# A change to a kernel

A Trainium2 kernel in raw Bass. Each change is traced through the code before it is run; then its result is given, and at the end why.

## The inputs

From the reference program:

~~~python
D_MODEL = 1024
BATCH = 1
SEQ = 512
DEPTH = 2
HEAD_DIM = 64
GROUP_HEADS = 4
GROUP_WIDTH = GROUP_HEADS * HEAD_DIM
N_GROUPS = 4
D_MIX = N_GROUPS * GROUP_WIDTH
NSA_HEADS = GROUP_HEADS
GDN_HEADS = GROUP_HEADS
MLSTM_HEADS = GROUP_HEADS
CMP_STRIDE = 16
CMP_BLOCK = 2 * CMP_STRIDE
CMP_HIDDEN = 256
SLC_BLOCK = 64
N_SLC = 16
N_LOCAL_SLC = 2
WINDOW = 512
Q_BLOCK = 128
FORCE = 1e6
N_BUCKETS = 32
MAX_DISTANCE = 128
SC_WIDTH = 3
GDN_CONV = 4
GDN_CHUNK = 64
MLSTM_CHUNK = 64
D_FF = 2816
N_SUBLAYERS = 3
EPS = 1e-6
D_IN = sum(s for _, s in IN_LAYOUT)
D_MIX_2 = D_MODEL
D_SGU = D_MIX_2 // 2
SGU_GROUPS = 4
SGU_GROUP_DIM = D_SGU // SGU_GROUPS
CHUNK = 128
D_ATTN = D_MIX_2 - D_SGU
N_HEADS = 4
HEAD_DIM_2 = D_ATTN // N_HEADS // 2
V_HEAD_DIM = 2 * HEAD_DIM_2
ROT_DIM = HEAD_DIM_2 // 4
ROPE_THETA = 500000.0
CONV_WIDTH = 3
D_IN_2 = 2 * D_SGU + 3 * D_ATTN
_first_inputs = second_inputs
_narrow_inputs = second_inputs
_drawn_inputs = setup_inputs
def setup_inputs(seed=0):
    out = dict(first_inputs(seed))
    for name, value in second_inputs(seed + 1).items():
        if name != "x":
            out[name + "_2"] = value
    return out
def setup_inputs(seed=0):
    import zlib
    import numpy as np
    out = dict(_drawn_inputs(seed))
    spreads = {}
    factors = {'q_norm_g': 8.0,
     'k_norm_g': 8.0,
     'gdn_norm_g': 8.0,
     'mlstm_norm_g': 8.0,
     'mix_norm_g': 2.828,
     'lambda_q1_2': 4.917,
     'lambda_k1_2': 3.483}
    for name, (base, spread) in spreads.items():
        noise = np.random.default_rng([zlib.crc32(name.encode()), seed]).standard_normal(out[name].shape)
        drawn = base * np.exp(spread * noise) if base else spread * noise
        out[name] = jnp.asarray(drawn.astype(out[name].dtype))
    for name, factor in factors.items():
        out[name] = (out[name] * factor).astype(out[name].dtype)
    return out
~~~

## The kernel

This version passes the check below. Parts that the changes do not touch are left out, as marked.

~~~python
from contextlib import ExitStack
import numpy as np
import concourse.bass as bass
from concourse import mybir
F32 = mybir.dt.float32
F32R = mybir.dt.float32r
I32 = mybir.dt.int32
ALU = mybir.AluOpType
ACT = mybir.ActivationFunctionType
AX = mybir.AxisListType
P = 128
T = 512
TT = T // P
D = 1024
KT = D // P
L = 2
FF = 2816
FT = FF // P
KH = FT // 2
EPS = 1e-6
NMOD = 9 * KT
N_NEXT = 3 * KT
# ... lines 23 to 88 left out
K_BE, K_GC, K_A, K_M, NCOL = 12, 16, 20, 24, 28
H = 4
HD = 64
NB = 32
# ... lines 93 to 113 left out
SEAM_W = (2, 0, 1, 2)
# ... lines 115 to 237 left out
X_ID, X_ONE, X_BO, X_CM, X_CMT, X_SA, X_CS, X_SG, X_EPS = 0, P, 2 * P, 3 * P, 4 * P, 5 * P, 5 * P + 4, 5 * P + 32, 5 * P + 33
# ... lines 239 to 246 left out
W2 = T // 2
HALVES = (slice(0, W2), slice(W2, T))
MS_BANK = (6, 5)
# ... lines 250 to 255 stand in the diff
    "h_hi": 48, "h_lo": 48, "mixc_in0": 16, "mixc_in1": 16, "mixc_in2": 16, "mixc_in3": 16, "pm": 28, "cv": 24,
    "conv_silu": 6, "g_sig": 2, "sm_v": 9, "sm_a": 5, "ar_ps": 1, "colp": 1, "b_pool": 6, "b_cv": 6, "b_ss": 1,
    "b_rs": 1, "n_sq": 7, "n_ss": 7, "n_rs": 7, "n_swap": 2, "n_out": 9, "d_nmp": 4, "mr_hl": 2, "ps_hi": 1, "ps_lo": 1, "d_nm": 4, "d_vt": 2, "d_vd": 2,
# ... lines 259 to 268 left out
SECOND_COUNTS = {"w_in0": 704, "w_in1": 704, "w_hi": 88, "w_lo": 88, "w_used": 88, "sil": 22, "g_mul": 22, "g_hi": 22,
    "g_lo": 22, "x_new": 16, "ada_in0": 16, "ada_in1": 16, "mod_set": 1, "pool": 26, "sumsq": 2, "ms": 4,
    "ln": 12, "rstd": 4, "last_sq": 4, "hf": 32, "h_hi": 32, "h_lo": 32, "pm": 20, "conv_silu": 8, "b_pool": 1,
    "b_cv": 3, "b_ss": 1, "b_rs": 1, "n_sq": 4, "n_ss": 4, "n_rs": 4, "n_out": 4, "d_vt": 4, "d_vd": 4,
# ... lines 273 to 279 stand in the diff
    return u // (2 * TT) * 2 + u % 2, u % (2 * TT) // 2
def wt_count(u):
# ... lines 282 to 400 left out
def build(nc, a, out):
    ctx = ExitStack()
    with ctx:
# ... lines 404 to 415 left out
        xT = place("xT", [P, KT, T])
        hH = place("hH", [P, KT, T], F32R)
        hL = place("hL", [P, KT, T], F32R)
# ... lines 419 to 421 left out
        wR = [place(f"wR{i}", [P, KH, P]) for i in range(2)]
# ... lines 423 to 438 left out
        sumsq = place("sumsq", [P, T])
        sqt = place("sqt", [P, T])
        rstd = place("rstd", [P, T])
        xn = place("xn", [P, 2, T])
        hf = place("hf", [P, 2, T])
        o_misc = top[0]
        sil = place("sil", [P, T])
        gf = place("gf", [P, T])
# ... lines 447 to 449 left out
        mod = place("mod", [P, NMOD + N_NEXT])
# ... lines 451 to 453 left out
        cond = place("cond", [P, D])
# ... lines 455 to 459 left out
        tab = place("tab", [NB + 1, H])
# ... lines 461 to 466 left out
        ada0 = [first_rows[c] for c in (0, 1, 2, 3, 4, 0, 1, 5)]
# ... lines 468 to 470 left out
        def pmv(name, tile, shape, dt=F32):
            return place(name, shape, dt, at=o_g + int(tile * TB))
        def htv(name, tile, shape, dt=F32):
            return place(name, shape, dt, at=o_h + int(tile * TB))
        OHR = pmv("ohr", 4, [NB + 1, 640])
        OHF = pmv("ohf", 5.25, [NB + 1, 1056])
# ... lines 477 to 489 left out
        RW = [pmv(f"RW{i}", t, [P, 4 * TT, P]) for i, t in enumerate((34, 38))]
        HB = [[place("hf11", [P, TT, W2], at=o_ex[0]), pmv("hf21", 42, [P, TT, W2])],
# ... lines 492 to 498 stand in the diff
        p1s, u2s = rstd[:, 0:W2], rstd[:, W2:T]
        xvs = place("xvs", [P, 2, W2], at=o_ex[0] + 2 * TB)
# ... lines 501 to 506 left out
        COL = pmv("COL", 33.5, [P, TT, NCOL])
        EM = pmv("EM", 33.75, [P, TT, H])
        EGC = pmv("EGC", 33.78125, [P, TT, H])
        NGC = pmv("NGC", 33.8125, [P, TT, H])
# ... lines 511 to 563 left out
        MX = place("MX", [P, 12], at=o_s + 1088 + 256)
# ... lines 565 to 609 left out
        ident = cst[:, X_ID:X_ID + P]
        ones = cst[:, X_ONE:X_ONE + P]
# ... lines 612 to 618 left out
        bank = [ctx.enter_context(nc.psum_tensor(f"bank{i}", [P, 512], F32)) for i in range(8)]
# ... lines 620 to 625 left out
        S = Names()
# ... lines 627 to 634 left out
        S.const_in = sem("const_in", False)
        S.x_in = sem("x_in", False)
        S.x_turned = sem("x_turned", False)
        S.x_copied = sem("x_copied", False)
        S.tab_in = sem("tab_in", False)
        S.tab_set = sem("tab_set", False)
        S.bias_ps = sem("bias_ps", False)
        S.bias_sb = sem("bias_sb", False)
        S.bias_out = sem("bias_out", False)
        S.skew_in = sem("skew_in", False)
        S.bm_ps = sem("bm_ps", False)
        S.bm_set = sem("bm_set", False)
        S.cb_set = sem("cb_set", False)
        S.fin = sem("fin", False)
        S.stored = sem("stored", False)
        S.pos_in = sem("pos_in", False)
        S.trig_v = sem("trig_v", False)
        S.trig_a = sem("trig_a", False)
        S.flat = sem("flat", False)
        S.cond = sem("cond", False)
        S.sq0 = sem("sq0")
        S.sq0_used = sem("sq0_used", False)
        S.ada0_done = sem("ada0_done", False)
        S.w_in0 = sem("w_in0")
        S.w_in1 = sem("w_in1")
        S.w_hi = sem("w_hi")
        S.w_lo = sem("w_lo")
        S.w_used = sem("w_used")
        S.sil = sem("sil")
        S.g_mul = sem("g_mul")
        S.g_hi = sem("g_hi")
        S.g_lo = sem("g_lo")
        S.x_new = sem("x_new")
        S.x_mid = sem("x_mid")
        S.x_part = sem("x_part")
        S.r_in0 = sem("r_in0")
        S.r_in1 = sem("r_in1")
        S.r_in = [S.r_in0, S.r_in1]
        S.q_sum = sem("q_sum")
        S.q_hi = sem("q_hi")
        S.q_lo = sem("q_lo")
        S.q_p = sem("q_p")
        S.q_c = sem("q_c")
        S.q_v = sem("q_v")
        S.q_s = sem("q_s")
        S.t_s = sem("t_s")
        S.t_hi = sem("t_hi")
        S.t_lo = sem("t_lo")
        S.t_d = sem("t_d")
        S.c_zero = sem("c_zero")
        S.o_used = sem("o_used")
        S.x_half = sem("x_half")
        S.par_in = sem("par_in", False)
        S.ada_in0 = sem("ada_in0")
        S.ada_in1 = sem("ada_in1")
        S.ada_in2 = sem("ada_in2")
        S.ada_in3 = sem("ada_in3")
        S.ada_sum = sem("ada_sum")
        S.ada_done = sem("ada_done")
        S.mod_set = sem("mod_set")
        S.pool = sem("pool")
        S.sumsq = sem("sumsq")
        S.ms = sem("ms")
        S.ln = sem("ln")
        S.rstd = sem("rstd")
        S.last_sq = sem("last_sq")
        S.half_ps = sem("half_ps")
        S.hf = sem("hf")
        S.h_hi = sem("h_hi")
        S.h_lo = sem("h_lo")
        S.mixc_in0 = sem("mixc_in0")
        S.mixc_in1 = sem("mixc_in1")
        S.mixc_in2 = sem("mixc_in2")
        S.mixc_in3 = sem("mixc_in3")
        S.pm = sem("pm")
        S.cv = sem("cv")
        S.conv_silu = sem("conv_silu")
        S.g_sig = sem("g_sig")
        S.sm_v = sem("sm_v")
        S.sm_a = sem("sm_a")
        S.ar_ps = sem("ar_ps")
        S.colp = sem("colp")
        S.b_pool = sem("b_pool")
        S.b_cv = sem("b_cv")
        S.b_ss = sem("b_ss")
        S.b_rs = sem("b_rs")
        S.n_sq = sem("n_sq")
        S.n_ss = sem("n_ss")
        S.n_rs = sem("n_rs")
        S.n_out = sem("n_out")
        S.n_swap = sem("n_swap")
        S.d_nmp = sem("d_nmp")
        S.mr_hl = sem("mr_hl")
        S.ps_hi = sem("ps_hi")
        S.ps_lo = sem("ps_lo")
        S.d_nm = sem("d_nm")
        S.d_vt = sem("d_vt")
        S.d_vd = sem("d_vd")
        S.d_one = sem("d_one")
        S.d_s = sem("d_s")
        S.d_wd = sem("d_wd")
        S.d_wt = sem("d_wt")
        S.d_nd = sem("d_nd")
        S.d_post = sem("d_post")
        S.d_sv = sem("d_sv")
        S.o_sq = sem("o_sq")
        S.o_v = sem("o_v")
        S.o_rs = sem("o_rs")
        S.o_t = sem("o_t")
        S.c_kt = sem("c_kt")
        S.c_v1 = sem("c_v1")
        S.c_vt = sem("c_vt")
        S.c_a = sem("c_a")
        S.c_bp = sem("c_bp")
        S.c_gp = sem("c_gp")
        S.c_grp = sem("c_grp")
        S.c_v2 = sem("c_v2")
        S.c_kk = sem("c_kk")
        S.c_kq = sem("c_kq")
        S.c_qd = sem("c_qd")
        S.c_xt = sem("c_xt")
        S.c_nk = sem("c_nk")
        S.c_z = sem("c_z")
        S.c_zc = sem("c_zc")
        S.c_xz = sem("c_xz")
        S.c_xu = sem("c_xu")
        S.c_zp = sem("c_zp")
        S.c_pu = sem("c_pu")
        S.c_u = sem("c_u")
        S.c_uc = sem("c_uc")
        S.c_w = sem("c_w")
        S.c_wc = sem("c_wc")
        S.c_wp = sem("c_wp")
        S.c_vn = sem("c_vn")
        S.c_o = sem("c_o")
        S.c_od = sem("c_od")
        S.c_sp = sem("c_sp")
        S.c_st = sem("c_st")
        S.a_x2 = sem("a_x2")
        S.a_x2h = sem("a_x2h")
        S.a_x2l = sem("a_x2l")
        S.a_v = sem("a_v")
        S.a_v6 = sem("a_v6")
        S.a_yc = sem("a_yc")
        S.a_exp = sem("a_exp")
        S.a_cmp = sem("a_cmp")
        S.a_cv = sem("a_cv")
        S.a_s = sem("a_s")
        S.a_l = sem("a_l")
        S.a_nm = sem("a_nm")
        S.a_e = sem("a_e")
        S.a_t = sem("a_t")
        S.a_tc = sem("a_tc")
        S.a_pv = sem("a_pv")
        S.a_yv = sem("a_yv")
        S.y_hi = sem("y_hi")
        S.y_lo = sem("y_lo")
        S.w_in = [S.w_in0, S.w_in1]
        S.ws_in = S.ada_in0
# ... lines 794 to 820 left out
        S.f_tap = S.c_z
        S.f_conv = S.c_xu
        S.ada_in = [S.ada_in0, S.ada_in1, S.ada_in2, S.ada_in3]
# ... lines 824 to 831 stand in the diff
        def begin(l):
            nonlocal par
            par = pars[l % 2]
            for s in layer_sems:
                base[s.num] = ADA_START.get(names[s.num], 0) + min(l, L) * FIRST_COUNTS.get(names[s.num], 0) + max(l - L, 0) * SECOND_COUNTS.get(names[s.num], 0)
# ... lines 837 to 842 left out
        def _(sp):
            sp.dma_start(cst[:, :], a["cst"]).then_inc(S.const_in, 16)
            sp.dma_start(xin[:, :, :], a["x"].rearrange("(t p) d -> p t d", p=P)).then_inc(S.x_in, 16)
            sp.dma_start(cond[:, :], bc(a["c"], [P, D])).then_inc(S.const_in, 16)
            sp.wait_ge(S.tab_set, 1)
            sp.dma_start(tab[0:NB, :], a["t5_table"]).then_inc(S.tab_in, 16)
            sp.dma_start(OHR[:, :], a["c_ohr"]).then_inc(S.tab_in, 16)
# ... lines 850 to 862 stand in the diff
            def unit(u, src, tiles, n, first=False):
                if not first:
                    sp.wait_ge(S.w_lo, at(S.w_lo, u - 1))
                sp.dma_start(wR[n][:, 0:tiles, :], src).then_inc(S.w_in[n], 16)
# ... lines 867 to 878 left out
            def columns(c, l, wait=True):
                if wait:
                    sp.wait_ge(S.ada_done, at(S.ada_done, c))
                s, _ = ada_slots(c)
                for j in range(2):
# ... lines 884 to 908 stand in the diff
                    unit(ubase + 2, w13[l, 2], KT, 0)
                    if f:
                        sp.wait_ge(S.c_o, at(S.c_o, TT))
                    pair(f, 0, wq, l)
                    unit(ubase + 3, w13[l, 3], KT, 1)
                    pair(f, 1, wq, l)
                sp.wait_ge(S.h_lo, at(S.h_lo, 2 * KT * (n + 1)))
# ... lines 916 to 1003 left out
        def _(act):
# ... lines 1005 to 1009 left out
            def hi_in(p, tiles):
                act.wait_ge(S.w_in[p % 2], at(S.w_in[p % 2], 16 * ((U_IN + p) // 2 + 1)))
                act.wait_ge(S.w_used, at(S.w_used, U_IN + freed(p) + 1))
                high = (wH[0], wH[1], third[0])[buffer(p)]
# ... lines 1014 to 1035 left out
            def sum_high(f, sub, i):
# ... lines 1037 to 1040 left out
                else:
                    if t == 2:
                        act.wait_ge(S.t_d, at(S.t_d, f + 1))
                    for k in range(TT):
                        c = 3 * sub * KT + TT + k
                        mm = act.activation(tH[t][:, k, :], tF[t][:, k, :], ACT.Identity,
                                            bias=mod[:, c:c + 1] if t == 1 else shd[:, k:k + 1])
# ... lines 1048 to 1070 left out
            def down_high(u, j, half):
                act.wait_ge(S.w_in[j % 2], at(S.w_in[j % 2], 16 * ((u + j) // 2 + 1)))
                raw = wR[j % 2] if j else RW[1]
                high = wH[j % 2] if j < KT - 1 else far[0][:, :, :] if half else tail[0]
                act.activation(high, raw[:, 0:KH, :], ACT.Copy).then_inc(S.w_hi, 1)
            def chunk(f, sub, q0, q1, u, half):
# ... lines 1077 to 1193 left out
            def norm(n, sub, u, xnew, start=False, wide=False):
                for e, c in enumerate(HALVES):
                    if e == 0:
                        last_norm(n, 0)
                    for k in range(KT):
                        act.wait_ge(S.hf, at(S.hf, 2 * KT * n + KT * e + k + 1))
                        act.activation(hH[:, k, c], HB[e][k // TT][:, k % TT, :] if wide else hf[:, k % 2, c], ACT.Identity,
                                       bias=mod[:, 3 * sub * KT + k:3 * sub * KT + k + 1]).then_inc(S.h_hi, 1)
# ... lines 1202 to 1227 left out
            def weights_d(u):
# ... lines 1229 to 1232 left out
                act.activation(WT_[:, u % 2, j * P:(j + 1) * P], WD[:, u % 2, :], ACT.Exp,
                               bias=COL[:, j, K_A + h:K_A + h + 1]).then_inc(S.d_wt, 1)
                if j < TT - 1:
                    act.activation(WT_[:, u % 2, (j + 1) * P:], NM[h][:, (j + 1) * P:], ACT.Exp,
                                   bias=COL[:, j, K_A + h:K_A + h + 1]).then_inc(S.d_wt, 1)
            def softmax_a(n, h):
# ... lines 1239 to 1246 left out
                if n < 2 * TT and h == H - 1:
                    act.wait_ge(S.a_nm, at(S.a_nm, n + 1))
                    w = (i + 1) * P
                    for g in range(H):
                        act.activation(LL[b][:, g, 0:w], LL[b][:, g, 0:w], ACT.Exp,
                                       bias=MX[:, 4 * (b + 1) + g:4 * (b + 1) + g + 1],
# ... lines 1253 to 1322 left out
            def mix_c():
# ... lines 1324 to 1327 left out
                for h in range(H):
                    act.wait_ge(S.c_grp, at(S.c_grp, h + 1))
                    for t in range(TT):
                        act.activation(SEG[h][:, t, :], bank[h][:, t * P:(t + 1) * P], ACT.Exp,
                                       bias=NGC[:, t, h:h + 1]).then_inc(S.c_a, 1)
# ... lines 1333 to 1387 left out
            def early_high(i0):
                for i in (i0, i0 + 1):
                    act.activation(YH[i][:, :], pm[:, Y_EARLY[i], :], ACT.Copy).then_inc(S.y_hi, 1)
            def mix_out():
                for m in range(KT - 1):
# ... lines 1393 to 1397 left out
                    act.activation(late_square(m), xT[:, m, :], ACT.Square).then_inc(S.sq0, 1)
            act.wait_ge(S.const_in, 32)
            act.activation(cond[:, :], cond[:, :], ACT.Silu).then_inc(S.cond, 1)
# ... lines 1401 to 1403 left out
            def first_high(u, tiles=((0, KT, None),)):
                act.wait_ge(S.w_in[u % 2], 16 * (u // 2 + 1))
                for k0, k1, w in tiles:
# ... lines 1407 to 1424 stand in the diff
                act.activation(BROW[:, 512:640], bank[5][0:H, 256:384], ACT.Copy)
                for b, c, w, o in ((4, 0, 512, 0), (7, 512, 512, 0), (5, 1024, 32, 384)):
                    mm = act.activation(CROW[:, c:c + w], bank[b][0:H, o:o + w], ACT.Copy)
                mm.then_inc(S.bias_sb, 1)
            def first_norm():
                for j in range(TT):
# ... lines 1431 to 1460 stand in the diff
                    act.wait_ge(S.bm_ps, h + 1)
                    act.activation(bm[:, h, :], bank[4 + h][:, :], ACT.Copy).then_inc(S.bm_set, 1)
# ... lines 1463 to 1578 left out
            def up2(ubase, next_tiles):
# ... lines 1580 to 1583 left out
                def turn(i, tiles, b=0):
# ... lines 1585 to 1593 left out
                    first = isinstance(i, int) and i == 1
# ... lines 1595 to 1625 left out
            act.wait_ge(S.ms, at(S.ms, 1))
# ... lines 1627 to 1633 left out
        def _(dve):
            dve.memset(tab[:, :], MASKED).then_inc(S.tab_set, 1)
            def dots(w, dst):
                return dve.tensor_tensor_reduce(w, w, cond[:, :], 1.0, 0.0, ALU.mult, ALU.add, dst)
# ... lines 1638 to 1644 stand in the diff
                dve.wait_ge(S.w_hi, at(S.w_hi, u + 1))
                dve.tensor_tensor(third[1][:, 0:tiles, :], wR[0][:, 0:tiles, :], third[0][:, 0:tiles, :].bitcast(F32),
                                  ALU.subtract).then_inc(S.w_lo, 1)
            def lo(u, tiles, n):
                dve.wait_ge(S.w_hi, at(S.w_hi, u + 1))
                dve.tensor_tensor(wL[n][:, 0:tiles, :], wR[n][:, 0:tiles, :], wH[n][:, 0:tiles, :].bitcast(F32),
                                  ALU.subtract).then_inc(S.w_lo, 1)
            def lo_in(p, tiles):
                dve.wait_ge(S.w_hi, at(S.w_hi, U_IN + p + 1))
                high, low = ((wH[0], wL[0]), (wH[1], wL[1]), third)[buffer(p)]
                dve.tensor_tensor(low[:, 0:tiles, :], wR[p % 2][:, 0:tiles, :], high[:, 0:tiles, :].bitcast(F32),
                                  ALU.subtract).then_inc(S.w_lo, 1)
            def dot(c, j):
# ... lines 1658 to 1660 left out
                if j:
                    dve.wait_ge(S.ada_sum, at(S.ada_sum, 2 * c + 2))
                    dve.tensor_copy(mod[:, 2 * KT + 2 * c:2 * KT + 2 * c + 2], acc[:, c % 2, :]).then_inc(S.ada_done, 1)
# ... lines 1664 to 1717 left out
            def down_low(u, j, half):
                dve.wait_ge(S.w_hi, at(S.w_hi, u + j + 1))
                raw = wR[j % 2] if j else RW[1]
                high, low = (wH[j % 2], wL[j % 2]) if j < KT - 1 else [w[:, :, :] for w in far] if half else tail
                dve.tensor_tensor(low, raw[:, 0:KH, :], high.bitcast(F32), ALU.subtract).then_inc(S.w_lo, 1)
            def chunk(f, sub, q0, q1, u, half, c=None):
# ... lines 1724 to 1844 left out
            def lo_seam(u, i):
                dve.wait_ge(S.w_hi, at(S.w_hi, u + i + 1))
                high, low = W3[SEAM_W[i]]
# ... lines 1848 to 1889 left out
            def norm(n, sub, u, last=None, wide=None):
                def full(e, k):
                    return hf[:, k % 2, HALVES[e]] if wide is None else HB[e][k // TT][:, k % TT, :]
                def high(e, k):
# ... lines 1894 to 1896 left out
                def low(e, k):
                    c = HALVES[e]
                    dve.wait_ge(S.h_hi, at(S.h_hi, 2 * KT * n + KT * e + k + 1))
                    dve.scalar_tensor_tensor(hL[:, k, c], full(e, k), mod[:, 3 * sub * KT + k:3 * sub * KT + k + 1],
                                             hH[:, k, c].bitcast(F32), ALU.add, ALU.subtract).then_inc(S.h_lo, 1)
# ... lines 1902 to 2383 left out
            def scaled(s, done):
                dve.scalar_tensor_tensor(modA[:, s * KT:(s + 1) * KT], mod[:, (3 * s + 1) * KT:(3 * s + 2) * KT], 1.0,
                                         col(C_NORM + s * KT, KT), ALU.add, ALU.mult).then_inc(S.mod_set, 1)
                if s == 1:
                    set_gate(s)
                dve.wait_ge(S.mod_set, at(S.mod_set, done + (2 if s == 1 else 1)))
# ... lines 2390 to 2402 stand in the diff
                    dve.wait_ge(S.mod0, 2 * c + 1)
                    dve.scalar_tensor_tensor(modA[:, c:c + 1], mod[:, KT + c:KT + c + 1], 1.0, col(C_NORM + c), ALU.add,
                                             ALU.mult).then_inc(S.mod0, 1)
                def normed(k):
                    if k == 0:
                        dve.wait_ge(S.x_copied, TT)
                        dve.wait_ge(S.rstd, 2)
                    dve.wait_ge(S.mod0, 2 * k + 2)
                    for e, c in enumerate(HALVES):
                        dve.scalar_tensor_tensor(HB[e][k // TT][:, k % TT, :], xT[:, k, c], modA[:, k:k + 1], rstd[:, c],
                                                 ALU.mult, ALU.mult).then_inc(S.hf, 1)
                def normed_low(k):
# ... lines 2415 to 2444 stand in the diff
                dve.tensor_scalar(gate[:, s * KT:(s + 1) * KT], mod[:, (3 * s + 2) * KT:(3 * s + 3) * KT],
                                  1.0 if s == 1 else 0.5, None, ALU.mult).then_inc(S.mod_set, 1)
            def prepare1(l):
                begin(l)
                dve.wait_ge(S.par_in, 16 * (l + 1))
                dve.tensor_tensor(mod[:, 0:2 * KT], mod[:, NMOD:NMOD + 2 * KT], col(C_ADAB, 2 * KT), ALU.add).then_inc(S.mod_set, 1)
# ... lines 2451 to 2590 left out
            def out_low(m):
                dve.wait_ge(S.w_hi, at(S.w_hi, V_OUT + m + 1))
                high, low = W4[OUT2_W[m]]
# ... lines 2594 to 2680 left out
            def up2(ubase, next_tiles):
# ... lines 2682 to 2688 left out
                def turn(i, tiles, b=0):
# ... lines 2690 to 2694 left out
                    first = isinstance(i, int) and i == 1
# ... lines 2696 to 2736 left out
        def _(pool):
# ... lines 2738 to 2824 left out
            def ffn(f, n, ubase, udn, between=None):
# ... lines 2826 to 2850 left out
                pool.wait_ge(S.w_lo, at(S.w_lo, ubase + 4))
                for i in range(4):
                    sums(2, i)
                for q0, q1 in ((2, Q_A - 1), (Q_A, NQ - 1)):
                    if q0 > 2:
                        pool.wait_ge(S.w_lo, at(S.w_lo, udn + KT - 1))
                        for i in range(2):
                            sums(q0, i)
# ... lines 2859 to 2886 stand in the diff
                mix_c()
# ... lines 2888 to 2893 stand in the diff
            def y_square(h):
                pool.wait_ge(S.s_y, at(S.s_y, 4 * h + 4))
                o = YD[:, :, h * P:(h + 1) * P]
                pool.tensor_tensor(YDQ[:, :, h * P:(h + 1) * P], o, o, ALU.mult).then_inc(S.o_sq, 1)
            def y_low(i):
                pool.wait_ge(S.y_hi, at(S.y_hi, i + 1))
                pool.tensor_tensor(YL2[i], pm[:, Y2_TILES[i], :], YH2[i].bitcast(F32), ALU.subtract).then_inc(S.y_lo, 1)
# ... lines 2901 to 2926 left out
        def _(pe):
            pe.wait_ge(S.const_in, 32)
            pe.wait_ge(S.x_in, 16)
            for k in range(KT):
                for t in range(TT):
                    mm = pe.transpose(bank[k][:, t * P:(t + 1) * P], xin[:, t, k * P:(k + 1) * P], ident)
# ... lines 2933 to 2954 stand in the diff
                    pe.matmul(bank[4 + h][:, :], FLIP[:, :], SKEW[:, h, :], start=True, stop=True).then_inc(S.bm_ps, 1)
            def products(o, n, tiles, rH, rL, k0, start, stop, ready=None):
                for k in range(tiles):
# ... lines 2958 to 2964 left out
            def open_three(u, n, late=False, ss=True):
                def part(j, e, k):
                    wh, wl = W3[SEAM_W[j]]
                    c = HALVES[e]
                    o = bank[j][:, c]
                    pe.matmul(o, wh[:, k, :], hH[:, k, c], start=k == 0, stop=False)
                    pe.matmul(o, wl[:, k, :], hH[:, k, c], start=False, stop=False)
                    mm = pe.matmul(o, wh[:, k, :], hL[:, k, c], start=False, stop=k == KT - 1)
                    if e and k == KT - 1:
                        mm.then_inc(S.w_used, 1)
                pe.wait_ge(S.w_lo, at(S.w_lo, u + 2))
                for e in range(2):
                    for k in range(KT):
                        pe.wait_ge(S.h_lo, at(S.h_lo, 2 * KT * n + KT * e + k + 1))
# ... lines 2979 to 2982 left out
                    if e == 0:
                        pe.wait_ge(S.w_lo, at(S.w_lo, u + 3))
                    for k in range(KT):
                        part(2, e, k)
            def first_four():
                def part(u, k):
                    wh, wl = FIRST_W[u] if u < 3 else next(w for k0, k1, w in fourth if k0 <= k < k1)
                    j = k if u < 3 else next(k - k0 for k0, k1, w in fourth if k0 <= k < k1)
                    o = bank[u][:, :]
                    pe.matmul(o, wh[:, j, :], hH[:, k, :], start=k == 0, stop=False)
                    pe.matmul(o, wl[:, j, :], hH[:, k, :], start=False, stop=False)
                    mm = pe.matmul(o, wh[:, j, :], hL[:, k, :], start=False, stop=k == KT - 1)
                    if k == KT - 1:
# ... lines 2996 to 3008 stand in the diff
                    if k >= 2:
                        part(2, k)
                    if k == 4:
                        pe.wait_ge(S.w_lo, 4)
# ... lines 3013 to 3082 left out
            def rows(o, w, k0, k1, c=slice(0, T)):
                wh, wl = w
                for k in range(k0, k1):
                    pe.matmul(o, wh[:, k, :], gHc[:, k, c], start=k == 0, stop=False)
# ... lines 3087 to 3093 stand in the diff
                        classical(f, Q_A + 1, j)
# ... lines 3095 to 3100 stand in the diff
                    with pe.Fori(0, 2) as j:
                        strassen(f, 4, j)
                        classical(f, 5, j)
                    strassen(f, Q_A - 1, 0)
                g = FT * f + NC * half
                if half:
                    pe.wait_ge(S.x_mid, at(S.x_mid, KT * f + KT))
                pe.wait_ge(S.w_lo, at(S.w_lo, u + 1))
                pe.wait_ge(S.g_lo, at(S.g_lo, g + NC - 1))
                rows(bank[2][:, :], (wH[0], wL[0]), 0, NC - 1)
                pe.wait_ge(S.g_lo, at(S.g_lo, g + NC))
                rows(bank[2][:, :], (wH[0], wL[0]), NC - 1, NC).then_inc(S.w_used, 1)
                def tile(m, n):
                    pe.wait_ge(S.w_lo, at(S.w_lo, u + m + 1))
                    if not isinstance(m, int) or m > 1:
                        pe.wait_ge(xdone, at(xdone, xbase + m - 1))
                    rows(bank[2 + n][:, :], (wH[n], wL[n]), 0, NC).then_inc(S.w_used, 1)
                tile(1, 1)
                tile(2, 0)
                with pe.Fori(0, 2) as j:
                    tile(2 * j + 3, 1)
                    tile(2 * j + 4, 0)
                pe.wait_ge(S.w_lo, at(S.w_lo, u + KT))
                pe.wait_ge(xdone, at(xdone, xbase + KT - 2))
                if not half:
                    rows(bank[3][:, :], tail, 0, NC).then_inc(S.w_used, 1)
                    return
                rows(bank[3][:, LO], far, 0, NC, LO).then_inc(S.half_ps, 1)
                rows(bank[5][:, HH], far, 0, 5, HH)
                ss()
                rows(bank[5][:, HH], far, 5, NC, HH).then_inc(S.w_used, 1)
# ... lines 3132 to 3144 stand in the diff
                    for n in range(2):
                        pe.wait_ge(S.w_lo, at(S.w_lo, ubase + 2 * m + n + 1))
                        if isinstance(m, int) and m == 0:
                            pe.wait_ge(S.g_lo, at(S.g_lo, gdone - (0 if n else KH)))
                        if n == 0 and later(at(S.x_new, xbase + m - 1)):
                            pe.wait_ge(S.x_new, at(S.x_new, xbase + m - 1))
                        products(bank[b][:, :], n, KH, gH, gL, n * KH, n == 0, n == 1)
                def last(m, b):
                    def part(n, k, e):
                        r, c = n * KH + k, HALVES[e]
                        o = bank[b + 2 * e][:, c]
                        pe.matmul(o, wH[n][:, k, :], gH[:, r, c], start=r == 0, stop=False)
                        pe.matmul(o, wL[n][:, k, :], gH[:, r, c], start=False, stop=False)
                        return pe.matmul(o, wH[n][:, k, :], gL[:, r, c], start=False, stop=r == FT - 1)
                    pe.wait_ge(S.w_lo, at(S.w_lo, ubase + 2 * m + 1))
                    pe.wait_ge(S.x_new, at(S.x_new, xbase + m - 1))
# ... lines 3161 to 3777 left out
            def out2():
                def rows(m, i0, i1, c=slice(0, T), b=0, done=S.w_used):
# ... lines 3780 to 3923 left out
def layout(inputs):
# ... lines 3925 to 3932 left out
    w_in = np.concatenate([f("w_in"), z(L, D, 1)], axis=2)[:, :, order]
# ... lines 3934 to 3947 left out
    rows = lambda w: w.reshape(L, 4, TT, P, 2, P).transpose(0, 1, 3, 2, 4, 5).reshape(L, 4, P, KT, P)
    cmp_w1 = np.concatenate([rows(f(n)) for n in ("cmp_k_w1", "cmp_v_w1")], axis=1)
    r["w_mix"] = np.stack([col_w[:, ORDER[UNIT[p]]] if p in UNIT else cmp_w1[:, (p - 12) // 2] for p in range(N_MIX)], axis=1)
    half = lambda w: w.reshape(L, 2, P, HD).transpose(0, 2, 1, 3)
    r["w2k"] = np.concatenate([half(f("cmp_k_w2"))] * 2, axis=3)
# ... lines 3953 to 3959 stand in the diff
    twice = lambda v: np.concatenate([v, v], axis=1)[:, :, None]
    small = z(L, P, 2)
# ... lines 3962 to 3994 left out
~~~

## The check

Each version is built for the chip and then run in the instruction-level simulator with its race detector on. The run must end, and the outputs must be finite and agree with the reference within bounds. A version can fail by a data race, a semaphore race, a deadlock, NaN or inf, wrong values, a read of memory that it has not written, or a refusal by the build. The simulator fills memory that was never written with NaN and refuses most reads of bytes that still belong to an earlier tile. The race detector takes semaphore waits and drains, with what follows from them, as order. Queue order serves between TensorE's matmuls and transposes, except in the row-tile case below; on another engine it does not order a compute instruction's write after an earlier compute instruction's read, whatever the distance. It also counts as data races, when nothing orders them, two engines on one PSUM bank and 32-partition quadrant, reads included; two matmuls from different row tiles of one tiling mode into one bank and quadrant; and two Pool instructions in which different Q7 cores both read or both write the same 16 partitions, the cores being counted from each operand's start partition. A wait on an engine's compute instruction covers its earlier compute instructions. Most reads of SBUF or PSUM bytes last written under another tensor's name are refused, padding included.

## Change 1, to the kernel above

~~~diff
--- before.py
+++ after.py
@@ -250,6 +250,7 @@
 LAST_BANK = ((0, 1), (4, 5), (6, 7), (2, 3))
 SUMS = slice(3 * P, 3 * P + TT)
 FIRST_TILES = (26, 30, 34, 38, 8, 12)
+FIRST_PE = 5
 FIRST_COUNTS = {"w_in0": 688, "w_in1": 688, "w_hi": 86, "w_lo": 86, "w_used": 86, "sil": 4, "g_mul": 4, "g_hi": 44,
     "g_lo": 44, "x_new": 24, "x_mid": 16, "ada_in0": 480, "ada_in1": 480, "ada_in2": 96, "ada_in3": 96, "ada_sum": 72,
     "ada_done": 36, "mod_set": 10, "pool": 30, "sumsq": 3, "ms": 6, "ln": 18, "rstd": 6, "last_sq": 6, "hf": 48,
@@ -273,7 +274,8 @@
     "o_sq": 4, "o_v": 12, "o_rs": 4, "o_t": 4, "c_kt": 8, "c_v1": 8, "c_vt": 4, "c_a": 4, "c_v2": 8, "c_qd": 8,
     "c_z": 44, "c_xu": 88, "c_u": 4, "c_uc": 4, "c_w": 4, "a_v": 32, "a_cv": 16, "a_s": 32, "a_l": 32,
     "a_nm": 16, "a_e": 32, "a_t": 16, "a_tc": 16, "a_pv": 16, "a_yv": 16, "y_hi": 8, "y_lo": 8, "x_half": 2, "half_ps": 2}
-ADA_START = {"ada_in0": 32, "ada_in1": 32, "ada_in2": 32, "ada_in3": 32, "c_z": TT, "c_xu": 2 * KT, "c_zc": TT, "c_pu": KT}
+ADA_START = {"ada_in0": 32, "ada_in1": 32, "ada_in2": 32, "ada_in3": 32, "c_z": TT, "c_xu": 2 * KT, "c_zc": KT - 1, "c_pu": 2,
+             "c_xz": 2 * FIRST_PE, "c_zp": FIRST_PE, "c_nk": 2}
 def later(i):
     return not isinstance(i, int) or i > 0
 def unit_d(u):
@@ -492,7 +494,11 @@
               [pmv("hf12", 16, [P, TT, W2]), pmv("hf22", 20, [P, TT, W2])]]
         far = [pmv(f"far{i}", t, [P, KH, P], F32R) for i, t in enumerate((22, 25))]
         spare = [pmv(f"spare{n}", 18 + 0.25 * i, [P, 1, P], F32R) for i, n in enumerate("HL")]
-        full_rows = [b[:, i, :] for b in (hf, xn) for i in range(2)]
+        squares = [sumsq[:, :], sqt[:, :]] + [b[:, i, :] for b in (hf, xn) for i in range(2)] + [sil[:, :], gf[:, :]]
+        CT = pmv("CT", 0, [P, KT, 32])
+        DS = [pmv(f"DS{i}", 0.5 + 0.5 * i, [P, 2 * P]) for i in range(2)]
+        picks = pmv("picks", 1.5, [P, 1])
+        DS_BANK, DC_BANK = (4, 5), (7, 2)
         fourth = ((0, 4, weights(8, 4)), (4, 7, weights(20, 3)), (7, 8, [w[:, :, :] for w in spare]))
         FIRST_W = ((wH[0], wL[0]), (wH[1], wL[1]), third)
         sA, sB = (place(f"sum{i}", [P, 2 * TT, P], at=at) for i, at in enumerate((o_wr, o_wr + KH * WT)))
@@ -824,8 +830,11 @@
         S.ada0_in = S.ada_in
         S.x_moved = S.c_z
         S.mod0 = S.c_xu
-        S.h_pool = S.c_zc
-        S.h_full = S.c_pu
+        S.sq_sum = S.c_zc
+        S.ct = S.c_pu
+        S.ds = S.c_xz
+        S.dc = S.c_zp
+        S.picks = S.c_nk
         bias_dram = nc.dram_tensor("bias_by_distance", (H, 640), F32, kind="Internal").ap()
         cbias_dram = nc.dram_tensor("bias_by_distance_up", (H, 1056), F32, kind="Internal").ap()
         base = {}
@@ -850,13 +859,11 @@
             sp.dma_start(OHF[:, :], a["c_ohf"]).then_inc(S.tab_in, 16)
             sp.dma_start(FLIP[:, :], a["c_flip"]).then_inc(S.tab_in, 16)
             sp.dma_start(par[:, 0:C_END1], a["par1"][0]).then_inc(S.par_in, 16)
-            for i in range(2):
-                sp.dma_start(wR[i][:, 0:KT, :], a["ffn1_w13"][0, i]).then_inc(S.w_in[i], 16)
             def ada_part(c):
                 if c >= 4:
                     sp.wait_ge(S.ada0_in[c % 4], 16)
                 if c in (5, 6):
-                    sp.wait_ge(S.ada0_done, c - 4)
+                    sp.wait_ge(S.dc, c - 4)
                 if c == 7:
                     sp.wait_ge(S.x_turned, KT)
                 sp.dma_start(ada0[c][:, :, :], a["ada_first"][:, 2 * c:2 * c + 2]).then_inc(S.ada0_in[c % 4], 16)
@@ -884,25 +891,27 @@
                     sp.dma_start(adaw[s + j][:, :], a["ada_w"][l, 2 * c + j]).then_inc(S.ada_in[s + j], 16)
             def ffn(f, ubase, udn, l, w13, wq, w2, n, c, c_end):
                 if f == 0 and l == 0:
-                    for k in range(3):
+                    for k in range(2):
+                        ada_part(k)
+                        sp.dma_start(wR[k][:, 0:KT, :], w13[l, k]).then_inc(S.w_in[k], 16)
+                    for k in range(2, 5):
                         ada_part(k)
                     unit(ubase + 2, w13[l, 2], KT, 0)
-                    ada_part(3)
+                    ada_part(5)
                     unit(ubase + 3, w13[l, 3], KT, 1)
-                    for k in range(4, KT):
+                    for k in range(6, KT):
                         ada_part(k)
-                    sp.wait_ge(S.ada0_done, 3)
+                    sp.wait_ge(S.dc, 4)
                     pair(f, 0, wq, l)
                     sp.wait_ge(S.bias_sb, 1)
                     sp.dma_start(bias_dram, BROW[:, :]).then_inc(S.bias_out, 16)
                     sp.dma_start(cbias_dram, CROW[:, :]).then_inc(S.bias_out, 16)
-                    sp.wait_ge(S.ada0_done, 4)
                     pair(f, 1, wq, l)
                     sp.wait_ge(S.bias_out, 32)
-                    sp.wait_ge(S.ada0_done, 7)
+                    sp.wait_ge(S.dc, 5)
+                    sp.wait_ge(S.ada0_done, 2)
                     sp.dma_start(SKEW[:, :, :], bass.AP(bias_dram.tensor, 0, [[1, P], [640, H], [1, T]])).then_inc(S.skew_in, 16)
                     sp.dma_start(CSKEW[:, :, :], bass.AP(cbias_dram.tensor, 0, [[1, P], [1056, H], [1, 896]])).then_inc(S.skew_in, 16)
-                    sp.wait_ge(S.h_pool, TT)
                 else:
                     for i in range(2):
                         unit(ubase + i, w13[l, i], KT, i)
@@ -1407,18 +1416,19 @@
                     high = (w or FIRST_W[u])[0]
                     mm = act.activation(high if w else high[:, 0:KT, :], wR[u % 2][:, k0:k1, :], ACT.Copy)
                 mm.then_inc(S.w_hi, 1)
-            def first_squares(k):
-                if k >= 2:
-                    act.wait_ge(S.sq0_used, k - 1)
+            def first_square(k):
                 if k % 2 == 0:
                     act.wait_ge(S.x_moved, k // 2 + 1)
                 else:
                     act.wait_ge(S.x_copied, k // 2 + 1)
-                mm = act.activation((sumsq, sqt)[k % 2][:, :], xT[:, k, :], ACT.Square)
+                mm = act.activation(squares[k], xT[:, k, :], ACT.Square)
                 if k < KT - 1:
                     mm.then_inc(S.sq0, 1)
                 else:
                     mm.then_inc(S.last_sq, 2)
+            def first_sums(c):
+                act.wait_ge(S.ds, 2 * c + 1)
+                act.activation(DS[c % 2][:, :], bank[DS_BANK[c % 2]][:, 0:2 * P], ACT.Copy).then_inc(S.ds, 1)
             def first_bias():
                 act.wait_ge(S.bias_ps, 1)
                 act.activation(BROW[:, 0:512], bank[3][0:H, :], ACT.Copy)
@@ -1431,30 +1441,33 @@
                     k = 2 * j + 1
                     act.wait_ge(S.x_turned, k + 1)
                     act.activation(xT[:, k, :], bank[k][:, :], ACT.Copy).then_inc(S.x_copied, 1)
-                    if j < 2:
-                        first_squares(j)
-                for k in range(2, KT):
-                    if k < 4:
-                        first_high(k - 2)
-                    first_squares(k)
-                first_high(2)
+                    first_square(2 * j)
+                    first_square(2 * j + 1)
+                act.wait_ge(S.ct, 1)
+                act.activation(CT[:, :, :], bank[4][:, 0:2 * P].rearrange("p (k c) -> p k c", k=KT), ACT.Copy).then_inc(S.ct, 1)
+                first_high(0)
+                first_sums(0)
+                first_high(1)
+                first_sums(1)
                 act.wait_ge(S.ms, 1)
                 act.activation(rstd[:, :], bank[MS_BANK[0]][:, :], ACT.Ln, bias=eps, scale=1.0 / D).then_inc(S.ln, 2)
                 logs[0] += 2
                 act.wait_ge(S.ln, 2)
                 act.activation(rstd[:, :], rstd[:, :], ACT.Exp, scale=-0.5).then_inc(S.rstd, 2)
+                first_sums(2)
                 for k in range(KT):
                     for e, c in enumerate(HALVES):
                         act.wait_ge(S.hf, 2 * k + e + 1)
                         act.activation(hH[:, k, c], HB[e][k // TT][:, k % TT, :], ACT.Identity,
                                        bias=mod[:, k:k + 1]).then_inc(S.h_hi, 1)
-                    if k % 2:
-                        for e, c in enumerate(HALVES):
-                            act.activation(full_rows[k // 2][:, c], HB[e][k // TT][:, k % TT, :], ACT.Identity,
-                                           bias=mod[:, k:k + 1]).then_inc(S.h_full, 1)
                     if k == 0:
+                        first_sums(3)
+                        first_high(2)
+                    if k == 1:
+                        first_sums(4)
+                    if k == 2:
                         first_high(3, fourth)
-                    if k == 1:
+                    if k == 3:
                         first_bias()
             def bias_tables():
                 for h in range(H):
@@ -1638,7 +1651,7 @@
             dve.wait_ge(S.cond, 1)
             def first(c):
                 dve.wait_ge(S.ada0_in[c % 4], 16 * (c // 4 + 1))
-                for j, t in enumerate((KT + c, c)):
+                for j, t in enumerate((c, KT + c)):
                     mm = dots(ada0[c][:, j, :], mod[:, NMOD + t:NMOD + t + 1])
                 mm.then_inc(S.ada0_done, 1)
             def lo_third(u, tiles=KT):
@@ -2390,13 +2403,18 @@
             def first_norm():
                 def low(n):
                     dve.wait_ge(S.w_hi, n + 1)
-                    high, low = FIRST_W[n]
-                    dve.tensor_tensor(low[:, 0:KT, :], wR[n][:, 0:KT, :], high[:, 0:KT, :].bitcast(F32),
-                                      ALU.subtract).then_inc(S.w_lo, 1)
+                    tiles = fourth if n == 3 else ((0, KT, [w[:, 0:KT, :] for w in FIRST_W[n]]),)
+                    for k0, k1, (high, low) in tiles:
+                        mm = dve.tensor_tensor(low, wR[n % 2][:, k0:k1, :], high.bitcast(F32), ALU.subtract)
+                    mm.then_inc(S.w_lo, 1)
                 def shifted(c):
-                    dve.wait_ge(S.ada0_done, c + 1)
                     both = mod[:, 0:2 * KT].rearrange("p (j t) -> p j t", j=2)[:, :, c]
-                    rows = mod[:, NMOD:NMOD + 2 * KT].rearrange("p (j t) -> p j t", j=2)[:, :, c]
+                    if c < FIRST_PE:
+                        dve.wait_ge(S.dc, c + 1)
+                        rows = bank[DC_BANK[c % 2]][:, 0:2]
+                    else:
+                        dve.wait_ge(S.ada0_done, c + 1 - FIRST_PE)
+                        rows = mod[:, NMOD:NMOD + 2 * KT].rearrange("p (j t) -> p j t", j=2)[:, :, c]
                     bias = col(C_ADAB, 2 * KT).rearrange("p (j t) -> p j t", j=2)[:, :, c]
                     dve.tensor_tensor(both, rows, bias, ALU.add).then_inc(S.mod0, 1)
                 def scaled_by(c):
@@ -2415,30 +2433,38 @@
                     for e, c in enumerate(HALVES):
                         dve.wait_ge(S.h_hi, 2 * k + e + 1)
                         dve.scalar_tensor_tensor(hL[:, k, c], HB[e][k // TT][:, k % TT, :], mod[:, k:k + 1],
-                                                 hH[:, k, c].bitcast(F32), ALU.add, ALU.subtract).then_inc(S.h_lo, 2)
+                                                 hH[:, k, c].bitcast(F32), ALU.add, ALU.subtract).then_inc(S.h_lo, 1)
                 def part(c):
-                    first(c)
+                    if c >= FIRST_PE:
+                        first(c)
                     shifted(c)
                     scaled_by(c)
                 begin(0)
                 for k in range(0, KT, 2):
                     dve.wait_ge(S.x_turned, k + 1)
                     dve.tensor_copy(xT[:, k, :], bank[k][:, :]).then_inc(S.x_moved, 1)
+                for k in range(1, KT):
+                    if k < KT - 1:
+                        dve.wait_ge(S.sq0, k + 1)
+                    else:
+                        dve.wait_ge(S.last_sq, 2)
+                    if k > 1:
+                        dve.wait_ge(S.sq_sum, k - 1)
+                    dve.tensor_tensor(squares[0], squares[0], squares[k], ALU.add).then_inc(S.sq_sum, 1)
                 dve.wait_ge(S.par_in, 16)
+                low(0)
                 part(0)
-                low(0)
+                low(1)
                 part(1)
-                low(1)
-                part(2)
                 normed(0)
                 normed(1)
-                for c in range(3, KT):
-                    if c % 2:
-                        normed_low(c - 3)
-                    part(c)
-                    normed(c - 1)
-                normed(KT - 1)
-                normed_low(KT - 2)
+                for k in range(KT):
+                    normed_low(k)
+                    if k + 2 < KT:
+                        part(k + 2)
+                        normed(k + 2)
+                    if k in (1, 3):
+                        low(2 + k // 2)
                 dve.tensor_tensor(shd[:, :], mod[:, TT:KT], mod[:, 0:TT], ALU.subtract).then_inc(S.t_d, 1)
                 dve.sem_inc(S.mod_set, 2)
             def set_gate(s):
@@ -2859,28 +2885,12 @@
                         pool.wait_ge(S.w_lo, at(S.w_lo, udn + KT))
                         for i in range(2, 4):
                             sums(q0, i)
-            def first_low():
-                def weights_low(u, tiles):
-                    pool.wait_ge(S.w_hi, u + 1)
-                    for k0, k1, (high, low) in tiles:
-                        mm = pool.tensor_tensor(low, wR[u % 2][:, k0:k1, :], high.bitcast(F32), ALU.subtract)
-                    mm.then_inc(S.w_lo, 1)
-                def normed_low(k):
-                    pool.wait_ge(S.h_full, k + 1)
-                    pool.tensor_tensor(hL[:, k, :], full_rows[k // 2], hH[:, k, :].bitcast(F32), ALU.subtract).then_inc(S.h_pool, 1)
-                pool.wait_ge(S.w_lo, 2)
-                weights_low(2, ((0, KT, [w[:, 0:KT, :] for w in FIRST_W[2]]),))
-                normed_low(1)
-                weights_low(3, fourth)
-                for k in range(3, KT, 2):
-                    normed_low(k)
             def layer1(l):
                 if l:
                     square_sum(-KT, 0)
                 else:
                     pool.sem_inc(S.pool, 2 * KT - 3)
                     pool.sem_inc(S.sumsq, 1)
-                    first_low()
                 ffn(0, 0, U_UP1, U_DN1, None if l else compressed_bias)
                 square_sum(0, 1)
                 mixers_in()
@@ -2888,6 +2898,11 @@
                 head_out(2, S.c_od, TT)
                 late_square_sum()
                 ffn(1, 2, U_UP2, U_DN2)
+            pool.memset(picks[:, :], 0.0).then_inc(S.picks, 1)
+            pool.wait_ge(S.picks, 1)
+            for g in range(4):
+                mm = pool.memset(picks[32 * g:32 * g + 1, :], 1.0)
+            mm.then_inc(S.picks, 1)
             for l in range(L):
                 begin(l)
                 layer1(l)
@@ -2933,22 +2948,47 @@
                 mm.then_inc(S.x_turned, 1)
             pe.wait_ge(S.x_copied, TT)
             pe.wait_ge(S.x_moved, TT)
+            pe.wait_ge(S.cond, 1)
             for k in range(KT):
-                if k < KT - 1:
-                    pe.wait_ge(S.sq0, k + 1)
-                else:
-                    pe.wait_ge(S.last_sq, 2)
-                mm = pe.matmul(bank[MS_BANK[0]][:, :], ones, (sumsq, sqt)[k % 2][:, :], start=k == 0, stop=k == KT - 1)
-                if k < KT - 1:
-                    mm.then_inc(S.sq0_used, 1)
-                else:
-                    mm.then_inc(S.ms, 2)
-            pe.wait_ge(S.tab_in, 64)
-            pe.matmul(bank[3][0:H, :], tab[:, :], OHR[:, 0:512], start=True, stop=True)
-            pe.matmul(bank[5][0:H, 256:384], tab[:, :], OHR[:, 512:640], start=True, stop=True)
-            for b, c, w, o in ((4, 0, 512, 0), (7, 512, 512, 0), (5, 1024, 32, 384)):
-                mm = pe.matmul(bank[b][0:H, o:o + w], tab[:, :], OHF[:, c:c + w], start=True, stop=True)
-            mm.then_inc(S.bias_ps, 1)
+                mm = pe.transpose(bank[4][:, 32 * k:32 * (k + 1)], cond[0:32, k * P:(k + 1) * P], ident[0:32, 0:32])
+            mm.then_inc(S.ct, 1)
+            def part_sums(c):
+                if c == 0:
+                    pe.wait_ge(S.ct, 2)
+                if c >= 2:
+                    pe.wait_ge(S.ds, 2 * c - 2)
+                pe.wait_ge(S.ada0_in[c % 4], 16 * (c // 4 + 1))
+                rows = ada0[c][:, :, :].rearrange("p a b -> p (a b)").rearrange("p (k o) -> p k o", k=KT)
+                for r in range(2):
+                    for g in range(4):
+                        mm = pe.matmul(bank[DS_BANK[c % 2]][32 * g:32 * (g + 1), 0:2 * P], CT[:, 4 * r + g, :], rows[:, 4 * r + g, :],
+                                       start=r == 0, stop=r == 1)
+                mm.then_inc(S.ds, 1)
+            def part_columns(c):
+                if c == 0:
+                    pe.wait_ge(S.picks, 2)
+                if c >= 2:
+                    pe.wait_ge(S.mod0, 2 * c - 3)
+                pe.wait_ge(S.ds, 2 * c + 2)
+                for j in range(2):
+                    mm = pe.matmul(bank[DC_BANK[c % 2]][:, j:j + 1], DS[c % 2][:, j * P:(j + 1) * P], picks[:, :], start=True, stop=True)
+                mm.then_inc(S.dc, 1)
+            part_sums(0)
+            pe.wait_ge(S.sq_sum, KT - 1)
+            pe.matmul(bank[MS_BANK[0]][:, :], ones, squares[0], start=True, stop=True).then_inc(S.ms, 2)
+            part_columns(0)
+            part_sums(1)
+            part_columns(1)
+            part_sums(2)
+            def bias_rows():
+                pe.wait_ge(S.tab_in, 64)
+                pe.wait_ge(S.dc, FIRST_PE)
+                pe.wait_ge(S.mod0, 2 * FIRST_PE)
+                pe.matmul(bank[3][0:H, :], tab[:, :], OHR[:, 0:512], start=True, stop=True)
+                pe.matmul(bank[5][0:H, 256:384], tab[:, :], OHR[:, 512:640], start=True, stop=True)
+                for b, c, w, o in ((4, 0, 512, 0), (7, 512, 512, 0), (5, 1024, 32, 384)):
+                    mm = pe.matmul(bank[b][0:H, o:o + w], tab[:, :], OHF[:, c:c + w], start=True, stop=True)
+                mm.then_inc(S.bias_ps, 1)
             def bias_tables():
                 pe.wait_ge(S.skew_in, 32)
                 for h in range(H):
@@ -2996,13 +3036,15 @@
                         mm.then_inc(S.w_used, 1)
                 pe.wait_ge(S.w_lo, 2)
                 for k in range(KT):
-                    if k % 2:
-                        pe.wait_ge(S.h_pool, k // 2 + 1)
-                    else:
-                        pe.wait_ge(S.h_lo, 2 * k + 4)
+                    pe.wait_ge(S.h_lo, 2 * k + 2)
                     for u in range(2):
                         part(u, k)
+                    if k < 3:
+                        part_columns(k + 2)
+                    if k < 2:
+                        part_sums(k + 3)
                     if k == 2:
+                        bias_rows()
                         pe.wait_ge(S.w_lo, 3)
                         for r in range(2):
                             part(2, r)
@@ -3087,7 +3129,7 @@
                     pe.matmul(o, wl[:, k, :], gHc[:, k, c], start=False, stop=False)
                     mm = pe.matmul(o, wh[:, k, :], gLc[:, k, c], start=False, stop=k == KH - 1)
                 return mm
-            def chunk(f, u, half, xdone, xbase, ss=None):
+            def chunk(f, u, half, xdone, xbase, ss=None, between=None):
                 if half:
                     with pe.Fori(0, 5) as j:
                         strassen(f, Q_A, j)
@@ -3095,6 +3137,8 @@
                     strassen(f, NQ - 1, 0)
                 else:
                     classical(f, 0)
+                    if between:
+                        between()
                     classical(f, 1, 0, 6)
                     strassen(f, 2, 0, True)
                     classical(f, 3)
@@ -3132,13 +3176,11 @@
             def ffn(f, ubase, udn, xbase, n, ss, between=None, late=False, start=False):
                 if start:
                     first_four()
-                    between()
-                    pe.wait_ge(S.bm_set, H)
                 else:
                     open_three(ubase, n, late)
                     pe.wait_ge(S.w_lo, at(S.w_lo, ubase + 4))
                     products_third(bank[3][:, :])
-                chunk(f, udn, 0, S.x_mid, KT * f)
+                chunk(f, udn, 0, S.x_mid, KT * f, None, between)
                 chunk(f, udn + KT, 1, S.x_new, xbase, ss)
             def down(ubase, xbase, gdone, ss=None):
                 def tile(m, b):
@@ -3953,7 +3995,9 @@
     r["w2v"] = half(f("cmp_v_w2"))
     ada = f("ada_w").transpose(0, 2, 1).reshape(L, NMOD, P, D)
     first = ada[:, 0:2 * KT]
-    r["ada_first"] = first[0].reshape(2, KT, P, D)[::-1].transpose(2, 1, 0, 3).reshape(P, 2 * KT, D)
+    by_row = first[0].reshape(2, KT, P, D).transpose(2, 1, 0, 3).reshape(P, 2 * KT, D)
+    by_col = first[0].reshape(2, KT, P, KT, P).transpose(4, 1, 3, 0, 2).reshape(P, 2 * KT, D)
+    r["ada_first"] = np.concatenate([by_col[:, 0:2 * FIRST_PE], by_row[:, 2 * FIRST_PE:]], axis=1)
     r["ada_w"] = np.concatenate([ada[:, 2 * KT:], np.concatenate([first[1:], first[-1:]])[:, 0:2 * KT]], axis=1)
     cols = lambda v: v.reshape(L, -1, P).transpose(0, 2, 1)
     taps = lambda v: v.reshape(L, v.shape[1], -1, P).transpose(0, 3, 2, 1).reshape(L, P, -1)
~~~

### Trace

1. Hunks in order:
 - FIRST_PE=5.
 - ADA_START: c_zc=7, c_pu=2, c_xz=10, c_zp=5, c_nk=2.
 - New squares list, CT, DS, picks, DS_BANK (4,5), DC_BANK (7,2).
 - Aliases sq_sum, ct, ds, dc, picks.
 - SP load order and waits. ACT first_square, first_sums, first_norm.
 - DVE order of the two dots; DVE first_norm takes all low parts.
 - Pool first_low removed, picks memsets added.
 - PE cond transposes, part_sums, part_columns, bias_rows; first_four schedule; `between` moved into chunk after `classical(f, 0)`, bm_set wait dropped.
 - layout: ada_first split into by_col and by_row.

2. Semaphore totals against the bases. sq_sum: k=1..7 gives 7 = KT-1. ct: PE 1, ACT 1 = 2. ds: two per c over five c = 10. dc = 5. picks: first memset 1, fourth of the loop 1 = 2. mod0: 2 per c over 8 = 16 = 2*KT. h_lo: 8 tiles, 2 halves, 1 each = 16, as before (DVE 4 tiles x 2 halves x 2). w_lo: low(0..3) = 4. All agree.

3. Can a ds wait be met by the wrong increment? PE part_sums(0) gives 1, ACT gives 2; part_columns(0) waits 2, then part_sums(1) gives 3, ACT 4; part_columns(1) waits 4; part_sums(2) gives 5, ACT 6; part_columns(2) waits 6; part_sums(3) gives 7, ACT 8; part_columns(3) waits 8; part_sums(4) gives 9, ACT 10; part_columns(4) waits 10. The increments are strictly serial, so each value has one source.

4. DS and bank reuse. first_sums(2) overwrites DS[0], read by part_columns(0); its wait ds>=5 is on part_sums(2), later on PE, and the Trainium skill's TensorE page has MATMULs completing in program order. part_sums(2) rewrites bank 4 after ds>=4 is already known. part_columns(2) rewrites bank 7 after mod0>=1, which is shifted(0)'s read; c=3 waits 3 and c=4 waits 5, the reads of c=1 and c=2. Closed.

5. Bank 2 carries the columns of c=3 and unit 2. Does part(2, r) overwrite it before DVE reads? At k=2 bias_rows comes first and waits `S.mod0, 2 * FIRST_PE` = 10, past shifted(3) and shifted(4). The same wait frees bank 7; dc 5 implies ds 10, so ACT has left 4 and 5. Closed.

6. Bank 3: ACT first_bias now runs after its k=3, and unit 3 writes bank 3 from k=4. PE at k=4 waits h_lo 10, DVE's normed_low(4), which waits h_hi 10, issued by ACT after first_bias. That chain covers the reads of banks 3, 4, 5, 7.

7. Deadlock in the opening phase. SP: ada 0, w0, ada 1, w1, ada 2..4, unit 2 (w_lo 1), ada 5 (dc 1), unit 3 (w_lo 2), ada 6 (dc 2), ada 7. DVE low(0) needs ACT first_high(0), which follows CT only. DVE part(0) needs dc 1: PE needs ds 2 from ACT, after first_high(0). ACT ms needs the DVE sums, earlier on DVE. ACT after k=0 waits ds 7: PE k=0 needs w_lo 2 and h_lo 2, and DVE gives the latter from h_hi 2, already posted. ACT first_high(2) needs unit 2, loaded after w_lo 1. Middle: PE k=1 needs h_lo 4 from h_hi 4; sums(4) follows. PE k=2 needs mod0 10; DVE part(4) needs dc 5, issued before bias_rows. ACT k=3 waits hf 8, from DVE normed(3) after dc 4. bias_ps then comes. Last: parts 5..7 use ada0_in counts 32, all issued. No cycle.

8. Row slots. ada0 index 5 reuses slot 0 after dc 1, index 6 slot 1 after dc 2. Pair 0 waits dc 4, which covers c=0..3. SKEW waits dc 5 and ada0_done 2, covering c=0..6, the same set as the old ada0_done 7. The removed h_pool wait is replaced by h_lo 16, since DVE now writes every hL.

9. Arithmetic. by_col transposes (j,c,o,k,p) to (p,c,k,j,o); the PE view "(k o)" has o = j*128+column, matching DS[:, j*P:(j+1)*P]. In quadrant g, r=0,1 sum chunks g and 4+g, start per quadrant clearing only its bank and quadrant, as the Trainium skill's PSUM page states. picks holds 1.0 at partitions 0, 32, 64, 96, summing the quadrants once. Column 0 is shift, column 1 scale; the DVE dots write t=c, KT+c with by_row j order 0,1. Values agree.

10. First writes. picks is zeroed, then waited for, then four single partitions are set; PE waits 2. CT is filled whole by ACT from eight transposes, each [128,32], after `S.cond`. DS is written over all four quadrants. squares: ACT writes each, DVE waits sq0 k+1 or last_sq 2, with sq_sum serialising the in-place sum; PE reads after 7. Output partitions 32g with M=32 are legal column tiles. The placement of xin is left out; ada 7 at tile 12 waits for x_turned while OHR at 4 does not, which suggests xin is clear of tiles 0 to 4.

11. Moved bias_tables. PE writes banks 4 to 7 after classical(f,0), with only skew_in waited, and classical(1) follows without bm_set. Whether classical(0) uses those banks, whose waits precede classical(1), and where ACT calls bias_tables, are in lines left out. first_bias's bank reads are covered by step 6. No fault can be derived from the printed lines; this is the open risk, both for a bank race and for ACT waiting on bm_ps.

12. Forecast: every new chain in the opening phase closes. The riskiest printed access is bank 2 shared by the columns of c=3 and unit 2, closed by `pe.wait_ge(S.mod0, 2 * FIRST_PE)`. The unseen bank schedule around the moved bias tables keeps some doubt. The version is expected to pass.

Verdict before the run: it passes the check (chance of passing: 64 in 100).

### Result

The version passed the check. It also gave the right result on a Trainium2 chip.

## Why change 1 passed

A near version failed with a data race:

~~~text
RaceCondition: Single-core race (core 0)
WRITE(picks_128) without proper synchronization with prior op WRITE(picks_128) which is Pool instruction #5, but this WRITE is only synchronized with Pool instructions through #4.
Prior Instruction I-11920 :  PL Memset out=[dt.float32@picks_128_set:[[1, 128], [1, 1]]] mode=Const constant=0 
Current Instruction I-11921 :  PL Memset out=[dt.float32@picks_128_set:[[1, 1], [1, 1]]] mode=Const constant=1065353216 
~~~

From that version to this one:

~~~diff
--- before.py
+++ after.py
@@ -276,5 +276,5 @@
     "a_nm": 16, "a_e": 32, "a_t": 16, "a_tc": 16, "a_pv": 16, "a_yv": 16, "y_hi": 8, "y_lo": 8, "x_half": 2, "half_ps": 2}
 ADA_START = {"ada_in0": 32, "ada_in1": 32, "ada_in2": 32, "ada_in3": 32, "c_z": TT, "c_xu": 2 * KT, "c_zc": KT - 1, "c_pu": 2,
-             "c_xz": 2 * FIRST_PE, "c_zp": FIRST_PE, "c_nk": 1}
+             "c_xz": 2 * FIRST_PE, "c_zp": FIRST_PE, "c_nk": 2}
 def later(i):
     return not isinstance(i, int) or i > 0
@@ -2899,5 +2899,6 @@
                 late_square_sum()
                 ffn(1, 2, U_UP2, U_DN2)
-            pool.memset(picks[:, :], 0.0)
+            pool.memset(picks[:, :], 0.0).then_inc(S.picks, 1)
+            pool.wait_ge(S.picks, 1)
             for g in range(4):
                 mm = pool.memset(picks[32 * g:32 * g + 1, :], 1.0)
@@ -2966,5 +2967,5 @@
             def part_columns(c):
                 if c == 0:
-                    pe.wait_ge(S.picks, 1)
+                    pe.wait_ge(S.picks, 2)
                 if c >= 2:
                     pe.wait_ge(S.mod0, 2 * c - 3)
~~~

The easiest place to break was `picks`. Pool zeroes all 128 partitions, then writes 1.0 at partitions 0, 32, 64 and 96. Between them stand `.then_inc(S.picks, 1)` and `pool.wait_ge(S.picks, 1)`; the last small memset brings the count to 2, on which PE waits.

The near version lacked that increment and wait. Its message names memset I-11920 over [1, 128] and I-11921 over [1, 1], the latter synchronized only through Pool instruction #4 while the former is #5. No offset is printed; the consecutive ids make `g` = 0 likely.

The check's statement gives the rule: waits and drains count as order, and among compute instructions queue order serves only between TensorE's matmuls and transposes, except in the row-tile case. The Trainium skill's GPSIMD page adds that consecutive Pool instructions are no barrier between Q7 cores. Cores are counted from the start partition, so partition 32 is core 2's in the zero fill but core 0's in the small memset; 64 and 96 behave alike. Partition 0 stays with core 0 in both. A late zero at 32, 64 or 96 would drop one quadrant from the `part_columns` sum. On a chip the near version was not run.

`c_nk` = 2 and PE's wait for 2 follow from the added increment.

The trace in hindsight. The forecast was right. Step 10 decided the place where the near version broke: "picks is zeroed, then waited for, then four single partitions are set; PE waits 2". It gave no Pool core rule, and step 12 ranked bank 2 as riskiest instead.

Step 7 is false in "which follows CT only": `first_high(0)` also waits `S.w_in[u % 2]` for 16, and its queue place follows all eight squares. Neither closes a cycle. The other counts recount correctly: ds 10, dc 5, mod0 16, h_lo 16, w_lo 4.

Step 10's placement of `xin` was a guess, and step 11 rested on left-out lines. The pass settles both for the checker: no refused read and no bank race. The correct chip output shows no harm in that run.

To carry over. When a Pool fill of a whole tile is followed by Pool memsets of single partitions inside it, check for a completion wait between them, and count the Q7 cores from each operand's start partition. Then recount the consumer's wait and the semaphore's starting base.
